# A change to a kernel

A Trainium2 kernel in Tile for eight cores. Each change is traced through the code before it is run; then its result is given, and at the end why.

## The inputs

From the reference program:

~~~python
D_MODEL = 1024
BATCH = 1
SEQ = 2048
DEPTH = 1
HEAD_DIM = 64
FOX_HEADS = 8
DIFF_HEADS = 4
FOX_WIDTH = FOX_HEADS * HEAD_DIM
DIFF_WIDTH = DIFF_HEADS * 2 * HEAD_DIM
MIX_WIDTH = FOX_WIDTH + DIFF_WIDTH
IN_WIDTH = 3 * FOX_WIDTH + FOX_HEADS + 3 * DIFF_WIDTH
D_FF = ((8 * D_MODEL // 3 + 255) // 256) * 256
BLOCK_Q = 128
EPS = 1e-6
kernel_name = "fox_diffattn_hybrid_adaln"
_drawn_inputs = setup_float32
def setup_float32(seed: int = 0) -> dict:
    key = jax.random.key(0)
    ks = jax.random.split(key, 20)
    f32 = jnp.float32
    nrm = lambda k, shape, s: jax.random.normal(k, shape, f32) * s
    d = D_MODEL
    return {
        "x": nrm(ks[0], (BATCH, SEQ, d), 1.0),
        "c": nrm(ks[1], (BATCH, d), 1.0),
        "ln1_g": 1.0 + nrm(ks[2], (DEPTH, d), 0.02),
        "ln2_g": 1.0 + nrm(ks[3], (DEPTH, d), 0.02),
        "w_ada": nrm(ks[4], (DEPTH, d, 6 * d), 0.5 * d ** -0.5),
        "b_ada": nrm(ks[5], (DEPTH, 6 * d), 0.02),
        "w_in": nrm(ks[6], (DEPTH, d, IN_WIDTH), d ** -0.5),
        "b_f": 1.5 + nrm(ks[7], (DEPTH, FOX_HEADS), 0.1),
        "fox_qk_g": 1.0 + nrm(ks[8], (DEPTH, 2, HEAD_DIM), 0.02),
        "diff_qk_g": 1.0 + nrm(ks[9], (DEPTH, 2, HEAD_DIM), 0.02),
        "diff_lam": nrm(ks[10], (DEPTH, 4, HEAD_DIM), 0.1),
        "diff_norm_g": 1.0 + nrm(ks[11], (DEPTH, 2 * HEAD_DIM), 0.02),
        "w_out": nrm(ks[12], (DEPTH, MIX_WIDTH, d), MIX_WIDTH ** -0.5),
        "w_gate": nrm(ks[13], (DEPTH, d, D_FF), d ** -0.5),
        "w_up": nrm(ks[14], (DEPTH, d, D_FF), d ** -0.5),
        "w_down": nrm(ks[15], (DEPTH, D_FF, d), D_FF ** -0.5),
    }
def setup_float32(seed=0):
    import zlib
    import numpy as np
    out = dict(_drawn_inputs(seed))
    spreads = {}
    factors = {'ln1_g': 8.0,
     'ln2_g': 8.0,
     'b_f': 8.0,
     'fox_qk_g': 8.0,
     'diff_qk_g': 8.0,
     'diff_lam': 3.723,
     'diff_norm_g': 26.131}
    for name, (base, spread) in spreads.items():
        noise = np.random.default_rng([zlib.crc32(name.encode()), seed]).standard_normal(out[name].shape)
        drawn = base * np.exp(spread * noise) if base else spread * noise
        out[name] = __import__('jax').numpy.asarray(drawn.astype(out[name].dtype))
    for name, factor in factors.items():
        out[name] = (out[name] * factor).astype(out[name].dtype)
    return out
def setup_inputs():
    return {k: jnp.asarray(v).astype(jnp.bfloat16) for k, v in setup_float32(0).items()}
~~~

## The kernel

This version passes the check below. Lines that stand in the diff are not repeated here, as marked.

~~~python
import numpy as np
import concourse.bass as bass
import concourse.tile as tile
from concourse import mybir
AF = mybir.ActivationFunctionType
ALU = mybir.AluOpType
AX = mybir.AxisListType
BF = mybir.dt.bfloat16
FH = mybir.dt.float16
F32 = mybir.dt.float32
PSUM = bass.MemoryType.PSUM
ALL = [list(range(8))]
D = 1024
S = 2048
NF = 22
EPS = 1e-6
SC = 64.0
NEG = -1.0e30
def input_shard_spec():
    return {"w_ada": (None, None, ("core_a", "core_b", "hbm"))}
def kernel(tc, ins, outs):
    nc = tc.nc
    out = outs[0]
    pid = nc.sync.partition_id()
    pidg = nc.gpsimd.partition_id()
    slopes = np.array([2.0 ** (-2.0 * (r // 2 + 1)) for r in range(8)])
    pidx = np.arange(128)
    tab = np.zeros((8, 128, 18), np.float32)
    for r in range(8):
        for t in range(16):
            tab[r, :, t] = slopes[r] / SC * (128 * t + pidx)
# ... lines 32 to 66 stand in the diff
        g2b = perm.tile([128, D], BF, name="g2b")
        mod48 = perm.tile([128, 48], F32, name="mod48")
        r16 = perm.tile([128, 16], F32, name="r16")
        a1 = perm.tile([128, 8], F32, name="a1")
        a2 = perm.tile([128, 8], F32, name="a2")
        vecT = perm.tile([128, 73], F32, name="vecT")
        small = perm.tile([128, 64], F32, name="small")
        modrow = perm.tile([8, 128], F32, name="modrow")
        modrecv = perm.tile([8, 8, 128], F32, name="modrecv")
        gdn = perm.tile([128, 1], F32, name="gdn")
        epsc = perm.tile([128, 1], F32, name="epsc")
        nc.vector.memset(epsc[:], EPS)
        def rstd_of(dst, ssq, n):
            nc.scalar.activation(dst, ssq, AF.Ln, bias=epsc[:], scale=1.0 / n)
            nc.scalar.activation(dst, dst, AF.Exp, scale=-0.5)
        nc.scalar.preload_act_table_set("natural_log_exp_and_others")
        attp = tc.tile_pool(name="attp", bufs=1)
        att = attp.__enter__()
# ... lines 85 to 131 stand in the diff
        cT = vecT[:, 0:8]
        nc.vector.tensor_scalar(small[:, 0:8], cT, -1.0, 80.0, ALU.mult, ALU.min)
        nc.scalar.activation(small[:, 0:8], small[:, 0:8], AF.Exp)
        nc.vector.tensor_scalar(small[:, 0:8], small[:, 0:8], 1.0, None, ALU.add)
        nc.vector.reciprocal(small[:, 8:16], small[:, 0:8])
        condh = perm.tile([128, 8], FH, name="condh")
        nc.vector.tensor_tensor(condh[:], cT, small[:, 8:16], ALU.mult)
# ... lines 139 to 147 stand in the diff
        pay = perm.tile([128, 8], F32, name="pay")
# ... lines 149 to 162 stand in the diff
        nc.vector.scalar_tensor_tensor(a1[:], mod48[:, 8:16], 1.0, vecT[:, 8:16], ALU.add, ALU.mult)
        nc.vector.scalar_tensor_tensor(a2[:], mod48[:, 32:40], 1.0, vecT[:, 16:24], ALU.add, ALU.mult)
        nc.vector.tensor_scalar(gdn[:], vecT[:, 72:73], 0.8, None, ALU.mult)
        wp = early.tile([128, 8, 449], FH, name="wp")
        for k in range(8):
            if k % 2 == 0:
                nc.vector.tensor_scalar(wp[:, k, :], wraw[:, k, :], a1[:, k:k + 1], None, ALU.mult)
            else:
                nc.scalar.activation(wp[:, k, :], wraw[:, k, :], AF.Copy, scale=a1[:, k:k + 1])
        shb = early.tile([128, 8, 128], FH, name="shb")
        nc.vector.tensor_copy(shb[:], mod48[:, 0:8].unsqueeze(2).to_broadcast([128, 8, 128]))
        psbias = pp.tile([128, 449], F32, name="psbias", tag="u")
        for k in range(8):
            nc.tensor.matmul(psbias[:], shb[:, k, :], wraw[:, k, :], start=(k == 0), stop=(k == 7))
        bbc = early.tile([128, 449], F32, name="bbc")
        nc.vector.tensor_copy(bbc[:], psbias[:])
# ... lines 179 to 185 stand in the diff
        for i in range(2):
            nc.vector.scalar_tensor_tensor(gk[0:64, i:i + 1], gt4[:, 2 * i:2 * i + 1], 0.125,
                                           gt4[:, 2 * i + 1:2 * i + 2], ALU.mult, ALU.mult)
        lprod = early.tile([128, 2, 64], F32, name="lprod")
        lsum = early.tile([128, 2], F32, name="lsum")
        sj = perm.tile([128, 1], F32, name="sj")
        lv = lamb[:].rearrange("p (a b) f -> p a b f", b=2)
        nc.vector.tensor_tensor(lprod[:], lv[:, :, 0, :], lv[:, :, 1, :], ALU.mult)
        nc.vector.tensor_reduce(lsum[:], lprod[:], axis=AX.X, op=ALU.add)
        nc.scalar.activation(lsum[:], lsum[:], AF.Exp)
        nc.vector.tensor_tensor(sj[:], lsum[:, 1:2], lsum[:, 0:1], ALU.subtract)
        nc.vector.tensor_scalar(sj[:], sj[:], -0.2, None, ALU.add)
        nc.vector.scalar_tensor_tensor(sj[:], sj[:], pc[:, 17:18], pc[:, 16:17], ALU.mult, ALU.add)
        for dst, base in ((g1b, 16), (g2b, 40)):
            for h in range(2):
                dg = early.tile([128, 4, 128], BF, name="dg", tag="dg", bufs=2)
                psd = pp.tile([128, 512], F32, name="psd", tag="s1", bufs=2)
                for i in range(4):
# ... lines 204 to 303 stand in the diff
            for m, col in ((0, 96), (1, 32)):
                nc.vector.tensor_scalar(ms[:, :, col], mx[:, m, :], -1.0 / SC, None, ALU.mult)
            ps = pp.tile([128, 512], FH, name="psmx", tag="tp")
# ... lines 307 to 313 stand in the diff
            started = [False, False]
            nk = 4 * c + 4
            for m in (0, 1):
                for kt in range(nk):
                    q0 = max(0, kt - 4 * c)
                    n = 512 - 128 * q0
                    ps = pp.tile([128, 512], F32, name="ps2", tag="s2", bufs=2)
                    kc, ki = divmod(kt, 4)
                    nc.tensor.matmul(ps[:, 0:n], K[kc][m][:, 128 * ki:128 * ki + 128], Q[c][m][:, 128 * q0:512], start=True, stop=(kt < 4 * c))
                    if kt >= 4 * c:
                        nc.tensor.matmul(ps[:, 0:128], idb[:], maskT[:], start=False, stop=True)
                    pt = att.tile([128, 512], BF, name="pt", tag="pt", bufs=4)
                    nc.scalar.activation(pt[:, 0:n], ps[:, 0:n], AF.Exp)
                    for q in range(q0, 4):
                        if m == 0:
                            o, b, rhs = fox[q], 1, V[:, kt, 0:65]
                        else:
                            o, b, rhs = dif[q], (0 if q < 3 else 1), V[:, kt, 65:194]
# ... lines 332 to 337 stand in the diff
            d3 = po[0][:, 0:387].rearrange("p (q e) -> p q e", e=129)
            nc.vector.reciprocal(ri[:, 0:4], fx[:, :, 0])
            nc.vector.reciprocal(ri[:, 4:7], d3[:, :, 128])
            nc.vector.reciprocal(ri[:, 7:8], po[1][:, 128:129])
            nc.vector.tensor_scalar(ri[:, 4:8], ri[:, 4:8], sj[:], None, ALU.mult)
            nc.vector.tensor_tensor(at[:, :, 0:64], fx[:, :, 1:65], ri[:, 0:4].unsqueeze(2).to_broadcast([128, 4, 64]), ALU.mult)
            nc.vector.tensor_tensor(at[:, 0:3, 64:192], d3[:, :, 0:128], ri[:, 4:7].unsqueeze(2).to_broadcast([128, 3, 128]), ALU.mult)
            nc.vector.tensor_scalar(at[:, 3, 64:192], po[1][:, 0:128], ri[:, 7:8], None, ALU.mult)
            rv = recv[c // 2][64 * (c % 2):64 * (c % 2) + 64, :, :]
# ... lines 347 to 372 stand in the diff
            rstd_of(s4[:], s4[:], 128)
            dn = late.tile([128, 4, 128], BF, name="dn", tag="dn", bufs=1)
            nc.vector.tensor_tensor(dn[:], dsum[:], s4[:].unsqueeze(2).to_broadcast([128, 4, 128]), ALU.mult)
            ps = pp.tile([128, 8, 128], BF, name="psmt", tag="tp")
            fo = late.tile([128, 4, 128], BF, name="fo", tag="fo", bufs=1)
            nc.gpsimd.tensor_copy(fo[:].rearrange("p a (j c) -> p a j c", j=2), rv[:, :, :, 0:64])
            for k in range(4):
# ... lines 380 to 386 stand in the diff
                po = pp.tile([128, 512], F32, name="pso", tag=f"po{h}")
                for k in range(8):
                    nc.tensor.matmul(po[:], mixT[:, k, :], wout[:, k, 512 * h:512 * h + 512], start=(k == 0), stop=(k == 7))
                hs = slice(512 * h, 512 * h + 512)
# ... lines 391 to 397 stand in the diff
            ps = pp.tile([128, 8, 128], BF, name="psht", tag="tp")
            for k in range(8):
                nc.tensor.transpose(ps[:, k, :], hn[:, 128 * k:128 * k + 128], idb[:])
# ... lines 401 to 407 stand in the diff
        down = late2.tile([128, NF, D], BF, name="down")
# ... lines 409 to 414 stand in the diff
                nf = min(4, NF - f0)
                pg = pp.tile([128, 4, 128], F32, name="pg", tag="s1", bufs=2)
                pu = pp.tile([128, 4, 128], F32, name="pu", tag="s2", bufs=2)
                for w, p in ((gate, pg), (up, pu)):
                    for i in range(nf):
                        f = f0 + i
                        for k in range(8):
                            nc.tensor.matmul(p[:, i, :], w[:, k, 128 * f:128 * f + 128], h2T[g][:, k, :], start=(k == 0), stop=(k == 7))
# ... lines 423 to 429 stand in the diff
                    nc.tensor.matmul(py[:], actT[:, f, :], down[:, f, 512 * h:512 * h + 512], start=(f == 0), stop=(f == NF - 1))
                hs = slice(512 * h, 512 * h + 512)
                yt = late.tile([128, 512], F32, name="yt", tag="sl", bufs=2)
                nc.vector.tensor_tensor(yt[:], py[:], g2b[:, hs], ALU.mult)
                nc.vector.tensor_tensor(og[:, hs], yt[:], x2[:, g, hs], ALU.add)
                og8 = late2.tile([128, 8, 512], BF, name="og8", tag="og8", bufs=1)
                with tc.collective(replica_groups=ALL, shared_outs=[og8[:]], sems=1) as cc:
                    inc = cc.remote_dma_broadcast_einops(og8[:], og[:, hs], remote_sem=cc.sems[0], repeat="R p f -> S p R f")
                    cc.wait_inc(cc.sems[0], inc, acquire=[og8[:]])
                ov = out[0].rearrange("(g a s p) d -> g a p s d", g=2, a=8, s=8)
                for a in range(8):
                    nc.sync.dma_start(ov[g, a][:, :, hs], og8[16 * a:16 * a + 16, :, :])
        late2p.__exit__(None, None, None)
        latep.__exit__(None, None, None)
~~~

## The check

Each version is built for the chip and then run in the instruction-level simulator with its race detector on. The run must end, and the outputs must be finite and agree with the reference within bounds. A version can fail by a data race, a semaphore race, a deadlock, NaN or inf, wrong values, a read of memory that it has not written, or a refusal by the build. The simulator fills memory that was never written with NaN and refuses most reads of bytes that still belong to an earlier tile. Tile gives a tile its slot at its first write; tiles of one tag take their slots in the order in which the code first writes them, while other ready work may be reordered; a deadlock over slots is found when the kernel is built. The race detector takes semaphore waits and drains, with what follows from them, as order. Queue order serves between TensorE's matmuls and transposes, except in the row-tile case below; on another engine it does not order a compute instruction's write after an earlier compute instruction's read, whatever the distance. It also counts as data races, when nothing orders them, two engines on one PSUM bank and 32-partition quadrant, reads included; two matmuls from different row tiles of one tiling mode into one bank and quadrant; and two Pool instructions in which different Q7 cores both read or both write the same 16 partitions, the cores being counted from each operand's start partition. A wait on an engine's compute instruction covers its earlier compute instructions. Most reads of SBUF or PSUM bytes last written under another tensor's name are refused, padding included.

## Change 1, to the kernel above

~~~diff
--- before.py
+++ after.py
@@ -32,35 +32,32 @@
         tab[r, :, 16] = 1.0 if r % 2 == 0 else 0.0
         tab[r, :, 17] = 0.0 if r % 2 == 0 else 1.0
     tabd = nc.inline_tensor(tab, name="percore")
-    idn = nc.inline_tensor(np.eye(128, dtype=np.float32), name="ident")
-    maskn = np.zeros((128, 512), np.float32)
-    maskn[:, 384:] = np.where(pidx[None, :] <= pidx[:, None], 0.0, NEG)
-    maskd = nc.inline_tensor(maskn, name="cmask")
-    trid = nc.inline_tensor((pidx[:, None] <= pidx[None, :]).astype(np.float32), name="trim")
-    mtd = nc.inline_tensor(np.where(pidx[:, None] <= pidx[None, :], 0.0, NEG).astype(np.float32), name="cmaskt")
+    cst = np.zeros((128, 4, 128), np.float32)
+    cst[:, 0] = np.eye(128)
+    cst[:, 1] = pidx[:, None] <= pidx[None, :]
+    cst[:, 2] = np.where(pidx[:, None] <= pidx[None, :], 0.0, NEG)
+    cst[:, 3] = np.where(pidx[None, :] <= pidx[:, None], 0.0, NEG)
+    cstd = nc.inline_tensor(cst, name="consts")
     with (
         tc.tile_pool(name="perm", bufs=1) as perm,
         tc.tile_pool(name="psum", bufs=1, space=PSUM) as pp,
         tc.tile_pool(name="dram", bufs=1, space=bass.MemoryType.DRAM) as dram,
     ):
-        idf = perm.tile([128, 128], F32, name="idf")
+        csf = perm.tile([128, 2, 128], F32, name="csf")
+        idf = csf[:, 0, :]
+        trif = csf[:, 1, :]
         idb = perm.tile([128, 128], BF, name="idb")
         idh = perm.tile([128, 128], FH, name="idh")
-        trif = perm.tile([128, 128], F32, name="trif")
         onesf = perm.tile([128, 128], F32, name="onesf")
         onesb = perm.tile([128, 128], BF, name="onesb")
         cmask = perm.tile([128, 512], BF, name="cmask")
+        maskT = perm.tile([128, 128], BF, name="maskT")
         pc = perm.tile([128, 18], F32, name="pc")
-        nc.gpsimd.dma_start(idf[:], idn[:])
-        nc.vector.tensor_copy(idb[:], idf[:])
-        nc.vector.tensor_copy(idh[:], idf[:])
-        nc.gpsimd.dma_start(trif[:], trid[:])
-        nc.gpsimd.dma_start(cmask[:], maskd[:])
-        maskT = perm.tile([128, 128], BF, name="maskT")
-        nc.gpsimd.dma_start(maskT[:], mtd[:])
         nc.vector.memset(onesf[:], 1.0)
         nc.vector.memset(onesb[:], 1.0)
         gate = perm.tile([128, 8, 2816], BF, name="gate")
+        wout = perm.tile([128, 8, D], BF, name="wout")
+        recv = [perm.tile([128, 8, 192], BF, name=f"recv{g}") for g in range(2)]
         xown = perm.tile([128, 2, D], BF, name="xown")
         x2 = perm.tile([128, 2, D], F32, name="x2")
         g1b = perm.tile([128, D], BF, name="g1b")
@@ -85,47 +82,68 @@
         earlyp = tc.tile_pool(name="early", bufs=1, side="right")
         early = earlyp.__enter__()
         vec = early.tile([128, 128], BF, name="vec")
+        nc.sync.dma_start(csf[:], cstd[:, 0:2, :])
         nc.sync.dma_start(vec[0:8, :], ins["c"][0].rearrange("(a b) -> a b", b=128))
-        wada = early.tile([128, 8, 768], BF, name="wada")
-        wsrc = ins["w_ada"][0].rearrange("(k p) n -> p k n", p=128)
-        nc.sync.dma_start(vec[24:72, :], ins["b_ada"][0].rearrange("(a b) -> a b", b=128))
         nc.sync.dma_start(vec[8:16, :], ins["ln1_g"][0].rearrange("(a b) -> a b", b=128))
         nc.sync.dma_start(vec[16:24, :], ins["ln2_g"][0].rearrange("(a b) -> a b", b=128))
+        nc.sync.dma_start(vec[24:72, :], ins["b_ada"][0].rearrange("(a b) -> a b", b=128))
         nc.sync.dma_start(vec[72:73, :], ins["diff_norm_g"][0].unsqueeze(0))
-        nc.sync.dma_start(wada[:, 0:4, :], wsrc[:, 0:4, :])
-        nc.sync.dma_start(wada[:, 4:8, :], wsrc[:, 4:8, :])
-        xst = early.tile([128, 2, D], BF, name="xst")
+        xst = early.tile([128, 2, D], BF, name="xst", tag="xT1")
         x0 = ins["x"][0]
         nc.sync.dma_start(xst[:], x0[bass.ds(pid * 256, 256), :].rearrange("(q p) d -> p q d", p=128))
-        nc.sync.dma_start(pc[:], tabd[bass.ds(pid, 1), :, :].rearrange("a p c -> (a p) c"))
+        wada = [early.tile([128, 4, 768], BF, name=f"wada{i}", tag=f"xT{2 + i}") for i in range(2)]
+        wsrc = ins["w_ada"][0].rearrange("(k p) n -> p k n", p=128)
+        for k in range(0, 8, 2):
+            nc.sync.dma_start(wada[k // 4][:, k % 4:k % 4 + 2, :], wsrc[:, k:k + 2, :])
+        xn = []
+        def loadx(t):
+            xt = early.tile([128, D], BF, name=f"xn{t}", tag="xn", bufs=5)
+            nc.sync.dma_start(xt[:], x0[128 * t:128 * t + 128, :])
+            xn.append(xt)
+        for t in range(4):
+            loadx(t)
         wraw = early.tile([128, 8, 449], BF, name="wraw")
         w0 = ins["w_in"][0].rearrange("(k p) n -> p k n", p=128)
         for dst, n, off in ((0, 64, pid * 64), (64, 64, pid * 64 + 512), (128, 64, pid * 64 + 1544),
                             (192, 64, pid * 64 + 2056), (256, 1, pid + 1536), (257, 64, pid * 64 + 1024),
                             (321, 128, (pid // 2) * 128 + 2568)):
             nc.sync.dma_start(wraw[:, :, dst:dst + n], w0[:, :, bass.ds(off, n)], allow_slow_non_contiguous=True)
-        xn = []
-        for t in range(16):
-            xt = early.tile([128, D], BF, name=f"xn{t}", tag="xn", bufs=6)
-            nc.sync.dma_start(xt[:], x0[128 * t:128 * t + 128, :])
-            xn.append(xt)
+        nc.sync.dma_start(pc[:], tabd[bass.ds(pid, 1), :, :].rearrange("a p c -> (a p) c"))
         bfb = early.tile([128, 1], BF, name="bfb")
         nc.sync.dma_start(bfb[:], ins["b_f"][:, bass.ds(pid, 1)].to_broadcast([128, 1]), allow_slow_non_contiguous=True)
-        gq = early.tile([128, 2], BF, name="gq")
         gqt = early.tile([4, 64], BF, name="gqt")
         nc.sync.dma_start(gqt[0:2, :], ins["fox_qk_g"][0])
         nc.sync.dma_start(gqt[2:4, :], ins["diff_qk_g"][0])
+        for t in range(4, 16):
+            loadx(t)
         lamb = early.tile([128, 4, 64], BF, name="lamb")
         nc.sync.dma_start(lamb[:], ins["diff_lam"][:].to_broadcast([128, 4, 64]))
+        csl = early.tile([128, 2, 128], F32, name="csl")
+        nc.sync.dma_start(csl[:], cstd[:, 2:4, :])
+        nc.vector.tensor_copy(idb[:], idf)
+        nc.vector.tensor_copy(idh[:], idf)
         xv = x0.rearrange("(g a s p) d -> g a s p d", g=2, a=8, s=8)
         for g in range(2):
             nc.sync.dma_start(
                 xown[:, g, :],
                 xv[g][:, bass.ds(pid, 1), :, :].rearrange("a s p d -> a (s p) d"),
             )
+        nc.sync.dma_start(wout[:], ins["w_out"][0].rearrange("(k p) n -> p k n", p=128))
         gsrc = ins["w_gate"][0].rearrange("(k p) n -> p k n", p=128)
         for k in range(8):
             nc.sync.dma_start(gate[:, k, :], gsrc[:, k, :])
+        xT = {}
+        def xtrans(t):
+            c, q = divmod(t, 4)
+            if q == 0:
+                xT[c] = early.tile([128, 8, 512], BF, name=f"xT{c}", tag=f"xT{c}")
+            ps = pp.tile([128, 8, 128], BF, name="psx", tag=("s1", "s2")[t % 2], bufs=2)
+            for k in range(8):
+                nc.tensor.transpose(ps[:, k, :], xn[t][:, 128 * k:128 * k + 128], idb[:])
+            if t % 3 == 2:
+                nc.scalar.copy(xT[c][:, :, 128 * q:128 * q + 128], ps[:])
+            else:
+                nc.vector.tensor_copy(xT[c][:, :, 128 * q:128 * q + 128], ps[:])
         psv = pp.tile([128, 80], BF, name="psv", tag="tp")
         nc.tensor.transpose(psv[:, 0:73], vec[0:73, :], idb[0:73, 0:73])
         nc.vector.tensor_copy(vecT[:], psv[:, 0:73])
@@ -139,9 +157,9 @@
         psm = pp.tile([128, 8], F32, name="psm", tag="u")
         for j in range(6):
             for k in range(8):
-                nc.tensor.matmul(psm[:, j:j + 1], wada[:, k, 128 * j:128 * j + 128], condh[:, k:k + 1],
+                nc.tensor.matmul(psm[:, j:j + 1], wada[k // 4][:, k % 4, 128 * j:128 * j + 128], condh[:, k:k + 1],
                                  start=(k == 0), stop=(k == 7))
-        junk = early.tile([128, D], BF, name="junk")
+        junk = early.tile([128, D], BF, name="junk", tag="xn", bufs=5)
         ss = small[:, 16:18]
         for q in range(2):
             nc.scalar.activation(junk[:], xst[:, q, :], AF.Square, accum_out=ss[:, q:q + 1])
@@ -149,14 +167,16 @@
         rstd_of(pay[:, 6:8], ss, D)
         nc.vector.tensor_copy(pay[:, 0:6], psm[:, 0:6])
         psr = pp.tile([8, 128], F32, name="psr", tag="tp")
-        nc.tensor.transpose(psr[:], pay[:], idf[:])
+        nc.tensor.transpose(psr[:], pay[:], idf)
         nc.vector.tensor_copy(modrow[:], psr[:])
         with tc.collective(replica_groups=ALL, shared_outs=[modrecv[:]], sems=1) as cc:
             inc = cc.remote_dma_broadcast_einops(modrecv[:], modrow[:], remote_sem=cc.sems[0], repeat="R p f -> S p R f")
             cc.wait_inc(cc.sems[0], inc, acquire=[modrecv[:]])
+        for t in range(16):
+            xtrans(t)
         psb = pp.tile([128, 8, 8], F32, name="psb", tag="tp")
         for r in range(8):
-            nc.tensor.transpose(psb[:, r, :], modrecv[:, r, :], idf[0:8, 0:8])
+            nc.tensor.transpose(psb[:, r, :], modrecv[:, r, :], csf[0:8, 0, 0:8])
         nc.vector.tensor_tensor(mod48[:].rearrange("p (r j) -> p r j", j=6), psb[:, :, 0:6],
                                 vecT[:, 24:72].rearrange("p (r j) -> p r j", j=6), ALU.add)
         nc.vector.tensor_copy(r16[:].rearrange("p (r j) -> p r j", j=2), psb[:, :, 6:8])
@@ -179,7 +199,7 @@
         nc.vector.tensor_tensor(bbc[:, 256:257], bbc[:, 256:257], bfb[:], ALU.add)
         psg = pp.tile([64, 4], BF, name="psg", tag="tp")
         nc.tensor.transpose(psg[:], gqt[:], idb[0:4, 0:4])
-        gk = perm.tile([96, 2], F32, name="gk")
+        gk = perm.tile([97, 2], F32, name="gk")
         gt4 = perm.tile([64, 4], F32, name="gt4")
         nc.vector.tensor_copy(gt4[:], psg[:])
         nc.vector.memset(gk[:], 1.0)
@@ -204,100 +224,89 @@
                     nc.vector.tensor_scalar(dg[:, i, :], idb[:], mod48[:, base + 4 * h + i:base + 4 * h + i + 1], None, ALU.mult)
                 nc.tensor.matmul(psd[:], onesb[:], dg[:].rearrange("p a b -> p (a b)"), start=True, stop=True)
                 nc.scalar.copy(dst[:, 512 * h:512 * h + 512], psd[:])
+        nc.vector.memset(cmask[:, 0:384], 0.0)
+        nc.vector.tensor_copy(cmask[:, 384:512], csl[:, 1, :])
+        nc.vector.tensor_copy(maskT[:], csl[:, 0, :])
         V = att.tile([128, 16, 194], BF, name="V")
         nc.gpsimd.memset(V[:, :, 0:1], 1.0)
         nc.gpsimd.memset(V[:, :, 193:194], 1.0)
-        stg = [att.tile([128, 4, 4, 96], FH, name=f"stg{i}") for i in range(2)]
+        stg = [att.tile([128, 4, 4, 98], FH, name=f"stg{i}") for i in range(2)]
         mst = [att.tile([128, 4, 128], FH, name=f"mst{i}") for i in range(2)]
         for i in range(2):
-            nc.gpsimd.memset(stg[i][:], 0.0)
-            nc.gpsimd.memset(stg[i][:, :, 0, 64:67], SC)
+            nc.gpsimd.memset(stg[i][:, :, :, 64:98], 0.0)
+            nc.gpsimd.memset(stg[i][:, :, 0, 64:66], SC)
             nc.gpsimd.memset(stg[i][:, :, 2, 64:65], SC)
+            nc.gpsimd.memset(stg[i][:, :, 1, 96:97], SC)
+            nc.gpsimd.memset(stg[i][:, :, 3, 96:97], SC)
             nc.gpsimd.memset(mst[i][:], 0.0)
         Q, K = [], []
         for c in range(4):
             Q.append([att.tile([97, 512], FH, name=f"Q{m}{c}") for m in range(2)])
             K.append([att.tile([97, 512], FH, name=f"K{m}{c}") for m in range(2)])
-            for m in range(2):
-                nc.gpsimd.memset(K[c][m][96:97, :], SC)
-        xT = [early.tile([128, 8, 512], BF, name=f"xT{c}") for c in range(4)]
-        lfacc = att.tile([128, 17], F32, name="lfacc")
-        nc.vector.memset(lfacc[:, 0:1], 0.0)
-        recv = [att.tile([128, 8, 192], BF, name=f"recv{g}") for g in range(2)]
-        def xtrans(t):
-            c, q = divmod(t, 4)
-            ps = pp.tile([128, 8, 128], BF, name="psx", tag="tp")
-            for k in range(8):
-                nc.tensor.transpose(ps[:, k, :], xn[t][:, 128 * k:128 * k + 128], idb[:])
-            if t % 2 == 0:
-                nc.vector.tensor_copy(xT[c][:, :, 128 * q:128 * q + 128], ps[:])
-            else:
-                nc.scalar.copy(xT[c][:, :, 128 * q:128 * q + 128], ps[:])
+        carry = att.tile([128, 4], F32, name="carry")
+        nc.vector.memset(carry[:, 0:1], 0.0)
         def inproj(c):
             st = stg[c % 2]
-            us = []
             ssq = att.tile([128, 4, 4], F32, name="ssq", tag="ssq", bufs=2)
-            zf = att.tile([128, 4], F32, name="zf", tag="zf", bufs=2)
+            u = att.tile([128, 4, 257], F32, name="u", tag="u", bufs=2)
             for q in range(4):
                 t = 4 * c + q
                 ps = pp.tile([128, 449], F32, name="psu", tag="u")
                 for k in range(8):
                     nc.tensor.matmul(ps[:], xT[c][:, k, 128 * q:128 * q + 128], wp[:, k, :], start=(k == 0), stop=(k == 7))
-                u = att.tile([128, 257], F32, name="u", tag="u", bufs=5)
-                nc.vector.scalar_tensor_tensor(u[:], ps[:, 0:257], r16[:, t:t + 1], bbc[:, 0:257], ALU.mult, ALU.add)
+                nc.vector.scalar_tensor_tensor(u[:, q, :], ps[:, 0:257], r16[:, t:t + 1], bbc[:, 0:257], ALU.mult, ALU.add)
                 nc.vector.scalar_tensor_tensor(V[:, t, 1:193], ps[:, 257:449], r16[:, t:t + 1], bbc[:, 257:449], ALU.mult, ALU.add)
                 sq = att.tile([128, 4, 64], F32, name="sq", tag="sq", bufs=2)
-                nc.scalar.activation(sq[:], u[:, 0:256].rearrange("p (a b) -> p a b", b=64), AF.Square)
+                nc.scalar.activation(sq[:], u[:, q, 0:256].rearrange("p (a b) -> p a b", b=64), AF.Square)
                 nc.vector.tensor_reduce(ssq[:, q, :], sq[:], axis=AX.X, op=ALU.add)
-                nc.gpsimd.tensor_copy(zf[:, q:q + 1], u[:, 256:257])
-                us.append(u)
+                yield 8 * 449
             rs = att.tile([128, 4, 4], F32, name="rs", tag="rs", bufs=2)
             rstd_of(rs[:], ssq[:], 64)
             az = att.tile([128, 4], F32, name="az", tag="az", bufs=2)
             lf = att.tile([128, 4], F32, name="lf", tag="lf", bufs=2)
-            nc.gpsimd.tensor_scalar(az[:], zf[:], -1.0, None, ALU.mult)
-            nc.gpsimd.tensor_scalar(lf[:], zf[:], 0.0, None, ALU.min)
-            nc.vector.tensor_tensor(az[:], az[:], zf[:], ALU.min)
+            zf = u[:, :, 256]
+            nc.vector.scalar_tensor_tensor(az[:], zf, -1.0, zf, ALU.mult, ALU.min)
             nc.scalar.activation(az[:], az[:], AF.Exp)
             nc.scalar.activation(az[:], az[:], AF.Ln, bias=1.0)
-            nc.gpsimd.tensor_tensor(lf[:], lf[:], az[:], ALU.subtract)
-            for q in range(4):
-                t = 4 * c + q
-                nc.gpsimd.tensor_tensor(lfacc[:, t + 1:t + 2], lfacc[:, t:t + 1], lf[:, q:q + 1], ALU.add)
+            nc.vector.scalar_tensor_tensor(lf[:], zf, 0.0, az[:], ALU.min, ALU.subtract)
             pscum = pp.tile([128, 4], F32, name="pscum", tag="tp")
-            nc.tensor.matmul(pscum[:], trif[:], lf[:], start=True, stop=False)
-            nc.tensor.matmul(pscum[:], onesf[:], lfacc[:, 4 * c:4 * c + 4], start=False, stop=True)
-            cm = att.tile([128, 4], F32, name="cm", tag="cm", bufs=2)
-            nc.vector.tensor_scalar(cm[:], pscum[:], -1.0 / SC, None, ALU.mult)
-            for i in range(3):
-                nc.gpsimd.tensor_copy(st[:, :, 1, 64 + i], cm[:])
-                if i < 2:
-                    nc.gpsimd.tensor_tensor(cm[:], cm[:], st[:, :, 1, 64 + i], ALU.subtract)
+            nc.tensor.matmul(pscum[:], trif, lf[:], start=True, stop=False)
+            for q in range(3):
+                nc.tensor.matmul(pscum[:, q + 1:4], onesf[:], lf[:, q:q + 1].to_broadcast([128, 3 - q]), start=False, stop=False)
+            nc.tensor.matmul(pscum[:], onesf[:], carry[:, c:c + 1].to_broadcast([128, 4]), start=False, stop=True)
+            if c < 3:
+                ls = att.tile([128, 1], F32, name="ls", tag="ls", bufs=2)
+                nc.vector.tensor_reduce(ls[:], lf[:], axis=AX.X, op=ALU.add)
+                nc.vector.tensor_tensor(carry[:, c + 1:c + 2], carry[:, c:c + 1], ls[:], ALU.add)
+            nc.vector.tensor_scalar(st[:, :, 1, 64], pscum[:], -1.0 / SC, None, ALU.mult)
+            nc.vector.scalar_tensor_tensor(st[:, :, 1, 65], pscum[:], -1.0 / SC, st[:, :, 1, 64], ALU.mult, ALU.subtract)
             nc.gpsimd.tensor_copy(st[:, :, 3, 64], pc[:, 4 * c:4 * c + 4])
             for q in range(4):
-                nc.vector.tensor_tensor(st[:, q, :, 0:64], us[q][:, 0:256].rearrange("p (a b) -> p a b", b=64),
+                nc.vector.tensor_tensor(st[:, q, :, 0:64], u[:, q, 0:256].rearrange("p (a b) -> p a b", b=64),
                                         rs[:, q, :].unsqueeze(2).to_broadcast([128, 4, 64]), ALU.mult)
             for i, (dst, m) in enumerate(((Q, 0), (K, 0), (Q, 1), (K, 1))):
-                ps = pp.tile([96, 512], FH, name="psq", tag="tp")
+                ps = pp.tile([97, 512], FH, name="psq", tag="tp")
                 for q in range(4):
-                    nc.tensor.transpose(ps[:, 128 * q:128 * q + 128], st[:, q, i, :], idh[:])
+                    nc.tensor.transpose(ps[:, 128 * q:128 * q + 128], st[:, q, i, 0:97], idh[:])
                 if dst is Q:
-                    nc.vector.tensor_copy(dst[c][m][0:96, :], ps[:])
+                    nc.vector.tensor_copy(dst[c][m][0:96, :], ps[0:96, :])
                 else:
-                    nc.scalar.activation(dst[c][m][0:96, :], ps[:], AF.Copy, scale=gk[:, m:m + 1])
-        def attention(c):
+                    nc.scalar.activation(dst[c][m][:], ps[:], AF.Copy, scale=gk[:, m:m + 1])
+                yield 512
+        def pass1(c):
             pm = att.tile([128, 2, 4, 4], F32, name="pm", tag="pm", bufs=2)
-            jk = att.tile([128, 512], BF, name="jk", tag="jk", bufs=1)
             for m in range(2):
                 for q in range(4):
                     for kc in range(c + 1):
                         n = 512 if kc < c else 128 * (q + 1)
                         ps = pp.tile([128, 512], F32, name="ps1", tag="s1", bufs=2)
-                        nc.tensor.matmul(ps[:, 0:n], Q[c][m][0:67, 128 * q:128 * q + 128], K[kc][m][0:67, 0:n], start=True, stop=True)
+                        nc.tensor.matmul(ps[:, 0:n], Q[c][m][0:66, 128 * q:128 * q + 128], K[kc][m][0:66, 0:n], start=True, stop=True)
                         if kc < c:
                             nc.vector.tensor_reduce(pm[:, m, q, kc:kc + 1], ps[:], axis=AX.X, op=ALU.max)
                         else:
+                            jk = att.tile([128, 512], BF, name="jk", tag="jk", bufs=1)
                             nc.vector.tensor_tensor_reduce(jk[:, 0:n], ps[:, 0:n], cmask[:, 512 - n:512], 1.0, NEG, ALU.add, ALU.max, pm[:, m, q, kc:kc + 1])
+                        yield n
             mx = att.tile([128, 2, 4], F32, name="mx", tag="mx", bufs=2)
             nc.vector.tensor_reduce(mx[:], pm[:, :, :, 0:c + 1], axis=AX.X, op=ALU.max)
             ms = mst[c % 2]
@@ -307,7 +316,9 @@
             for q in range(4):
                 nc.tensor.transpose(ps[:, 128 * q:128 * q + 128], ms[:, q, :], idh[:])
             nc.vector.tensor_copy(Q[c][0][96:97, :], ps[96:97, :])
-            nc.vector.tensor_copy(Q[c][1][96:97, :], ps[32:33, :])
+            nc.scalar.copy(Q[c][1][96:97, :], ps[32:33, :])
+            yield 512
+        def pass2(c):
             po = [pp.tile([128, 512], F32, name=f"po{i}", tag=f"po{i}") for i in range(2)]
             fox = [po[1][:, 129 + 65 * q:129 + 65 * q + 65] for q in range(4)]
             dif = [po[0][:, 129 * q:129 * q + 129] for q in range(3)] + [po[1][:, 0:129]]
@@ -332,6 +343,7 @@
                         nc.tensor.matmul(o, pt[:, 128 * (q - q0):128 * (q - q0) + 128], rhs, start=not started[b],
                                          stop=(kt == 4 * c + q), skip_group_check=True)
                         started[b] = True
+                    yield n + (n // 128) * (65 if m == 0 else 129)
             at = att.tile([128, 4, 192], BF, name="at", tag="at", bufs=2)
             ri = att.tile([128, 8], F32, name="ri", tag="ri", bufs=2)
             fx = po[1][:, 129:389].rearrange("p (q e) -> p q e", e=65)
@@ -347,26 +359,37 @@
             with tc.collective(replica_groups=ALL, shared_outs=[rv], sems=1) as cc:
                 inc = cc.remote_dma_broadcast_einops(rv, at[:], remote_sem=cc.sems[0], rearrange="R (S pl) q c -> S (q pl) R c")
                 cc.wait_inc(cc.sems[0], inc, acquire=[rv])
-        for t in range(16):
-            xtrans(t)
-        for c in range(4):
-            inproj(c)
-            attention(c)
+            yield 0
+        tot_in = 4 * 8 * 449 + 4 * 512
+        def tot1(c):
+            return 8 * 512 * c + 2 * 1280 + 512
+        def tot2(c):
+            return (8 * c) * 512 + 2 * 1280 + (16 * c + 10) * 194
+        def merge(*streams):
+            live = [[0, tot, g] for g, tot in streams]
+            while live:
+                s = min(live, key=lambda e: e[0] / e[1])
+                try:
+                    s[0] += next(s[2])
+                except StopIteration:
+                    live.remove(s)
+        merge((inproj(0), tot_in))
+        merge((inproj(1), tot_in), (pass1(0), tot1(0)))
+        merge((inproj(2), tot_in), (pass1(1), tot1(1)), (pass2(0), tot2(0)))
+        merge((inproj(3), tot_in), (pass1(2), tot1(2)), (pass2(1), tot2(1)))
         earlyp.__exit__(None, None, None)
         latep = tc.tile_pool(name="late", bufs=1, side="right", reuse_waits="tile")
         late = latep.__enter__()
-        wout = late.tile([128, 8, D], BF, name="wout")
         up = late.tile([128, 8, 2816], BF, name="up")
-        nc.sync.dma_start(wout[:], ins["w_out"][0].rearrange("(k p) n -> p k n", p=128))
         usrc = ins["w_up"][0].rearrange("(k p) n -> p k n", p=128)
         for k in range(8):
             nc.sync.dma_start(up[:, k, :], usrc[:, k, :])
-        h2T = []
-        for g in range(2):
+        h2T = [None, None]
+        def outproj(g):
             rv = recv[g][:].rearrange("p (h j) c -> p h j c", j=2)
             dsum = late.tile([128, 4, 128], F32, name="dsum", tag="dsum", bufs=1)
             nc.vector.tensor_tensor(dsum[:], rv[:, :, 0, 64:192], rv[:, :, 1, 64:192], ALU.add)
-            dsq = late.tile([128, 4, 128], F32, name="dsq", tag="dsq", bufs=1)
+            dsq = late.tile([128, 4, 128], F32, name="dsq", tag="sl", bufs=2)
             nc.scalar.activation(dsq[:], dsum[:], AF.Square)
             s4 = late.tile([128, 4], F32, name="s4", tag="s4", bufs=2)
             nc.vector.tensor_reduce(s4[:], dsq[:], axis=AX.X, op=ALU.add)
@@ -380,7 +403,7 @@
                 nc.tensor.transpose(ps[:, k, :], fo[:, k, :], idb[:])
             for k in range(4):
                 nc.tensor.transpose(ps[:, 4 + k, :], dn[:, k, :], idb[:])
-            mixT = late.tile([128, 8, 128], BF, name="mixT", tag="mixT", bufs=1)
+            mixT = late.tile([128, 8, 128], BF, name="mixT", tag="mh", bufs=1)
             nc.vector.tensor_copy(mixT[:, 0:4, :], ps[:, 0:4, :])
             nc.vector.tensor_scalar(mixT[:, 4:8, :], ps[:, 4:8, :], gdn[:], None, ALU.mult)
             for h in range(2):
@@ -391,7 +414,7 @@
                 nc.vector.tensor_tensor(x2[:, g, hs], po[:], g1b[:, hs], ALU.mult)
                 nc.vector.tensor_tensor(x2[:, g, hs], x2[:, g, hs], xown[:, g, hs], ALU.add)
             s1 = late.tile([128, 1], F32, name="s1", tag="s1t", bufs=2)
-            hn = late.tile([128, D], BF, name="hn", tag="hn", bufs=1)
+            hn = late.tile([128, D], BF, name="hn", tag="mh", bufs=1)
             nc.scalar.activation(hn[:], x2[:, g, :], AF.Square, accum_out=s1[:])
             rstd_of(s1[:], s1[:], D)
             nc.scalar.activation(hn[:], x2[:, g, :], AF.Copy, scale=s1[:])
@@ -401,7 +424,10 @@
             ht = late.tile([128, 8, 128], BF, name=f"h2T{g}")
             for k in range(8):
                 nc.vector.tensor_scalar(ht[:, k, :], ps[:, k, :], a2[:, k:k + 1], mod48[:, 24 + k:25 + k], ALU.mult, ALU.add)
-            h2T.append(ht)
+            h2T[g] = ht
+        merge((pass1(3), tot1(3)), (pass2(2), tot2(2)))
+        outproj(0)
+        merge((pass2(3), tot2(3)))
         attp.__exit__(None, None, None)
         late2p = tc.tile_pool(name="late2", bufs=1, reuse_waits="tile")
         late2 = late2p.__enter__()
@@ -409,6 +435,7 @@
         dsrc = ins["w_down"][0].rearrange("(f p) n -> p f n", p=128)
         for f in range(0, NF, 2):
             nc.sync.dma_start(down[:, f:f + 2, :], dsrc[:, f:f + 2, :])
+        outproj(1)
         for g in range(2):
             actT = late.tile([128, NF, 128], BF, name="actT", tag="actT", bufs=1)
             for f0 in range(0, NF, 4):
@@ -423,7 +450,7 @@
                 sl = late.tile([128, 4, 128], F32, name="sl", tag="sl", bufs=2)
                 nc.scalar.activation(sl[:, 0:nf, :], pg[:, 0:nf, :], AF.Silu)
                 nc.vector.tensor_tensor(actT[:, f0:f0 + nf, :], sl[:, 0:nf, :], pu[:, 0:nf, :], ALU.mult)
-            og = late.tile([128, D], BF, name="og", tag="og", bufs=1)
+            og = late.tile([128, D], BF, name="og", tag="mh", bufs=1)
             for h in range(2):
                 py = pp.tile([128, 512], F32, name="py", tag=f"po{h}")
                 for f in range(NF):
~~~

### Trace

1. Hunks in order.
- Constants: four inline tensors become one, `cst`. `idf` and `trif` become views of `csf`; `wout` and `recv` move to `perm`.
- Loads: `xst` takes tag `xT1`, and `wada` splits into two tiles on tags `xT2` and `xT3`. `xn` drops to five slots. `xtrans` moves up, with `psx` on PSUM tags `s1`/`s2` and `xT{c}` allocated at q == 0.
- `junk` takes tag `xn`, bufs=5. `psr` and `psb` use views of `csf`, and the sixteen `xtrans` calls follow the collective.
- `gk` grows to 97 rows. Masks come from `csl`. `stg` grows to 98 columns, and row 96 of K now comes through the transpose.
- `inproj`: one `u` tile per chunk, `carry` instead of `lfacc`, two fp16 terms for the cumulative sum.
- Attention is split into `pass1` and `pass2`, generators interleaved by `merge`.
- Late part: `outproj(g)`; `dsq` shares tag `sl`; `mixT`, `hn` and `og` share `mh`.

2. Constants. `cst[:, 0]` is the identity, 1 is `pidx[:, None] <= pidx[None, :]`, 2 the transposed mask, 3 the plain mask. `csf` loads 0:2, and `csl` loads 2:4. `cmask[:, 384:512]` takes `csl[:, 1, :]` (index 3) and `maskT` takes `csl[:, 0, :]` (index 2). The columns 0:384 get a memset. Every byte matches the old tables and is written before its first read.

3. `wada[k // 4][:, k % 4, ...]`: the DMA loop runs k = 0, 2, 4, 6 and writes slices 0:2 and 2:4 of tile 0, then of tile 1. The matmul for k = 5 reads tile 1, slice 1. The index is right.

4. Slots of tag `xT1`. The pool has bufs=1, so `xst` and `xT[1]` are the same single slot. `xst` is first written by its DMA. `xT[1]` is first written by the copy out of `psx` in `xtrans(4)`. That copy therefore waits for the release of `xst`, whose readers are the two instructions `nc.scalar.activation(junk[:], xst[:, q, :], AF.Square, ...)`. Can those two run before `xtrans(4)`?

5. They write `junk`, so `junk` must have a slot of tag `xn`. In code order the first writes on that tag are: `for t in range(4): loadx(t)`, then `for t in range(4, 16): loadx(t)`, then the Square into `junk`. `junk` is the 17th tile on five slots. Tiles of one tag are first written in code order, so `junk` needs 17 − 5 = 12 earlier `xn` tiles released.

6. How many can be released without `junk`? The only readers of `xn[t]` are the transposes of `xtrans(t)`.
- t = 0 to 3: these copy to `xT[0]`, whose tag `xT0` belongs to nothing else. Four tiles are released, and xn5 to xn8 come in beside xn4.
- t = 4 to 7: the transposes need only `psx` slots, not `xT[1]`. Even t uses `s1` and odd t uses `s2`, two slots each. psx4 and psx6 fill `s1`; psx5 and psx7 fill `s2`. So xn4 to xn7 are also released, and xn9 to xn12 are loaded.
- t = 8: `psx` needs an `s1` slot. It is held by psx4 and psx6, whose copies write `xT[1]`, and `xT[1]` waits for `xst`.
At most eight tiles are released, against twelve required. Resident are xn8 to xn12; xn13, xn14, xn15 and then `junk` wait.

7. Can reordering escape this? Could `xtrans(8)` go ahead of `xtrans(4)`, since `xT[2]` needs only `wada[0]`? psx8 is later than psx4 and psx6 on tag `s1`, so they take their slots first, and neither frees its slot without the copy. Could the Square go earlier? It is the first write of `junk`, and the order within tag `xn` puts it after xn15. The cycle is closed: Square waits for a slot, the slot waits for xn8 to xn11 to be transposed, psx8 waits for the copies of t = 4 and 6, those wait for `xst`, and `xst` waits for Square. No data values and no timing enter.

8. Does a printed line put a write of `junk` before `loadx(4)`? The tile is created after the `psm` matmuls, and the name cannot be written before then. Nothing breaks the cycle.

9. Remaining places, briefly. `psq` is [97, 512] fp16, 1024 bytes, within one bank. `stg` columns 64:98 are memset and 0:64 are written by `inproj`, so the transpose of 0:97 reads written bytes. K row 96 holds SC by `stg[:, :, 1, 96:97]` and `stg[:, :, 3, 96:97]`, scaled by `gk` = 1. Q row 96 is written by `pass1` before `pass2`.

10. `pscum`: the first matmul with start=True writes all four columns, then q = 0 adds to columns 1:4, q = 1 to 2:4, q = 2 to 3:4, and the carry to all. One group in one bank; the Trainium skill says matmuls without the first flag add where the bit is set, so the sum is right. `az` becomes min(−z, z) and `lf` becomes min(z, 0) − log(1 + e^−|z|), as before. The second fp16 term leaves a residue far below the bounds.

11. Space, in bytes from printed tiles padded to 32: `perm` about 93,376, `att` 50,272, `early` 65,824, total 209,472. The late phase is 93,376 + 65,152 + `late2` 53,248 = 211,776. The Trainium skill leaves about 208 KiB, so both fit, the second with about 1,000 bytes to spare.

12. Weighing. The slot cycle through `junk`, `xT1` and `s1` holds on every schedule, and it is met while the kernel is built, before any value is computed. A space refusal is a distant second because the margin is thin. The forecast is a deadlock over slots, found by the build.

Verdict before the run: it deadlocks (chance of passing: 4 in 100).

### Result

The version deadlocked.

~~~text
concourse.bass_interp.DeadlockException: Deadlock detected!
Tile xT1_334 (needed by I-344, InstTensorCopy from kernel.py::146) is waiting for a slot of tag 'xT1' (without tag= or offset=, a tile's tag is its name) of pool 'early' (bufs=1); all of that tag's slots are held by xst_149.
Tile psx_376 (needed by I-377, InstMatmult from kernel.py::142) is waiting for a slot of tag 's1' of pool 'psum' (bufs=2); all of that tag's slots are held by psx_335, psx_355.
Tile psx_386 (needed by I-387, InstMatmult from kernel.py::142) is waiting for a slot of tag 's2' of pool 'psum' (bufs=2); all of that tag's slots are held by psx_345, psx_365.
Tile xn13_197 (needed by I-198, InstDMACopy from kernel.py::101) is waiting for a slot of tag 'xn' of pool 'early' (bufs=5); all of that tag's slots are held by xn10_191, xn11_193, xn12_195, xn8_187, xn9_189.
If the tiles on a line above must be live at the same time, raise bufs= for their tag or give some of them another tag.
Core 0, ins I-200, InstDMACopy from kernel.py::101 deadlocked waiting for instruction I-198, InstDMACopy from kernel.py::101 to start in instruction I-200
Core 0, ins I-202, InstDMACopy from kernel.py::101 deadlocked waiting for instruction I-200, InstDMACopy from kernel.py::101 to start in instruction I-202
Core 0, ins I-279, InstActivation from kernel.py::165 deadlocked waiting for instruction I-202, InstDMACopy from kernel.py::101 to start in instruction I-279
Core 0, ins I-280, InstActivation from kernel.py::165 deadlocked waiting for instruction I-279, InstActivation from kernel.py::165 to complete in instruction I-280
Core 0, ins I-280, InstActivation from kernel.py::165 deadlocked waiting for instruction I-202, InstDMACopy from kernel.py::101 to start in instruction I-280
Core 0, ins I-282, InstActivation from kernel.py::77 deadlocked waiting for instruction I-280, InstActivation from kernel.py::165 to complete in instruction I-282
[cut]
~~~

## Trying a fix

Steps 5 to 7 found it: xT1_334 waits for xst_149, whose readers at line 165 (I-279, I-280) wait behind I-202, the last `xn` load; xn13_197 and both psx tiles close the ring. `junk` needs a slot free before `xtrans`; `xT0` supplies one without extra bytes.

~~~diff
--- before.py
+++ after.py
@@ -160,5 +160,5 @@
                 nc.tensor.matmul(psm[:, j:j + 1], wada[k // 4][:, k % 4, 128 * j:128 * j + 128], condh[:, k:k + 1],
                                  start=(k == 0), stop=(k == 7))
-        junk = early.tile([128, D], BF, name="junk", tag="xn", bufs=5)
+        junk = early.tile([128, D], BF, name="junk", tag="xT0")
         ss = small[:, 16:18]
         for q in range(2):
~~~

`junk` becomes the first tile of tag `xT0`, so the Squares need only `xst`; they free it and `junk` before the first `xtrans` copies want `xT0` and `xT1`. `xT2` and `xT3` wait only for the `psm` matmuls. The slot stays 8,192 bytes, so the totals of 209,472 and 211,776 stand. The risk left is a second fault later on: the interleaved passes, the partial `pscum` matmuls or the thin space margin. Recounting them shows none. Chance of passing: 82 in 100.

The patched version passed the check.

The run confirms that the cycle is gone and that the late totals, the `pscum` group and the merged passes hold in the check; the patched version was not run on a chip. The patch cures the fault. It gives up one overlap: the first copy into `xT[0]` now waits for both Squares. Moving the Squares ahead of the loop that loads xn4 to xn15 would be another place, untried.

## Why change 1 failed

The deciding rule is the one that the setting states: tiles of one tag are first written in code order. A tile's first write therefore also waits until every earlier tile of the tag has been first written, and for whatever frees the slots that those writes and its own need.

In the kernel before the change `junk` had its own tag, `xst` shared no tag, and `psx` stood on `tp`, so the Squares waited for none of the transposes.

On a chip. The build stops while the instructions are being ordered, so no program exists and nothing reaches a chip.

The trace in hindsight. Steps 4 to 7 decided it, and they hold. The sums of step 11 recount as 209,472 and 211,776 bytes. The patched version keeps both, since `junk` is smaller than the `xT0` slot, and its pass shows that the space suffices.

To carry over. When a tile joins the tag of a rotating stream, count how many earlier tiles of that tag must be released before its first write, and check that none of those releases waits, directly or through slots of other tags, for that first write or for anything that depends on it.
